# A change to a kernel

A Trainium2 kernel in Tile. Each change is traced through the code before it is run; then its result is given, and at the end why.

## The inputs

From the reference program:

~~~python
D_MODEL = 1024
BATCH = 1
SEQ = 512
DEPTH = 1
CHUNK = 64
MAX_STREAM_CHUNKS = 64
POOL_WINDOWS = (2, 4, 8, 16)
POOL_GROUPS = len(POOL_WINDOWS)
D_POOL = D_MODEL // 2
POOL_GW = D_POOL // POOL_GROUPS
D_CONV = D_MODEL // 2
CONV_WIDTH = 31
N_HEADS = 8
QK_NOPE = 64
QK_ROPE = 32
V_HEAD = 64
Q_LORA = 384
KV_LORA = 256
ROPE_THETA = 10000.0
Q_BLOCK = 128
N_BRANCH = 3
OFF_CONV = D_POOL
OFF_Q = OFF_CONV + 2 * D_CONV
OFF_KV = OFF_Q + Q_LORA
OFF_KR = OFF_KV + KV_LORA
OFF_GATE = OFF_KR + QK_ROPE
D_IN = OFF_GATE + N_BRANCH * D_MODEL
IN_SPLITS = (OFF_CONV, OFF_Q, OFF_KV, OFF_KR, OFF_GATE)
N_EXPERTS = 16
N_GROUPS = 4
EXPERTS_PER_GROUP = N_EXPERTS // N_GROUPS
TOPK_GROUPS = 1
TOP_K = 2
D_EXPERT = 512
MOE_BLOCK = 128
D_PLE = 256
DEEPNORM_ALPHA = (2 * DEPTH) ** 0.25
DEEPNORM_BETA = (8 * DEPTH) ** -0.25
LN_EPS = 1e-5
RMS_EPS = 1e-6
kernel_name = 'hybrid_pool_conv_mla_moe_deepnorm'
~~~

The reference program's inputs, by name, type and shape:

~~~text
x: float32 [1, 512, 1024]
p: float32 [1, 1, 512, 256]
positions: int32 [1, 512]
ln_in_g: float32 [1024]
ln_in_b: float32 [1024]
w_in: float32 [1, 1024, 5280]
b_gate: float32 [1, 3, 1024]
pool_w: float32 [1, 4, 128, 128]
pool_scale: float32 [1, 512]
pool_proj: float32 [1, 512, 1024]
conv_dw: float32 [1, 31, 512]
conv_b: float32 [1, 512]
conv_ln_g: float32 [1, 512]
conv_ln_b: float32 [1, 512]
conv_proj: float32 [1, 512, 1024]
q_norm_g: float32 [1, 384]
w_uq: float32 [1, 384, 768]
kv_norm_g: float32 [1, 256]
w_ukv: float32 [1, 256, 1024]
mla_proj: float32 [1, 512, 1024]
w_out: float32 [1, 1024, 1024]
ln1_g: float32 [1, 1024]
ln1_b: float32 [1, 1024]
w_router: float32 [1024, 16]
router_bias: float32 [16]
exp_w_up: float32 [1, 16, 1024, 1024]
exp_w_down: float32 [1, 16, 512, 1024]
ple_proj: float32 [1, 256, 1024]
ple_gate: float32 [1, 1024, 1024]
ln2_g: float32 [1, 1024]
ln2_b: float32 [1, 1024]
~~~

## The kernel

This version passes the check below. Parts that the changes do not touch are left out, as marked.

~~~python
import itertools
import math
from collections import deque
from contextlib import ExitStack
import concourse.bass as bass
import concourse.tile as tile
from concourse import mybir
from concourse._compat import with_exitstack
from concourse.masks import make_identity
F32 = mybir.dt.float32
F32R = mybir.dt.float32r
BF = mybir.dt.bfloat16
I32 = mybir.dt.int32
AF = mybir.ActivationFunctionType
OP = mybir.AluOpType
# ... lines 16 to 18 left out
P = 128
T = 512
D = 1024
KD = D // P
NT = T // P
NH = 8
E = 16
F = 512
CW = 31
ALPHA = 2.0 ** 0.25
LN_EPS = 1e-5
RMS_EPS = 1e-6
OFF_CONV = 512
# ... lines 32 to 38 stand in the diff
NR = 8
NS = 7
NR2 = 6
NR3 = 3
# ... lines 43 to 53 stand in the diff
def trunk_kernel(ctx: ExitStack, tc: tile.TileContext, a, out, dbg=None):
    nc = tc.nc
    dbg = dbg or {}
    def pool(stack, name, side="left", **kw):
        return stack.enter_context(tc.tile_pool(name=name, bufs=1, side=side, reuse_waits="tile", **kw))
    const = pool(ctx, "const")
    small = pool(ctx, "small")
# ... lines 61 to 67 stand in the diff
    h_d = dram.tile([T, D], F32, name="h_d")
    h1_d = dram.tile([T, D], F32, name="h1_d")
    mg_d = dram.tile([D, T], F32, name="mg_d")
    th_d = dram.tile([D, T], F32, name="th_d")
    acc_d = dram.tile([T + P, D], F32, name="acc_d")
    def unit(name, shape, dt=F32R):
        return gen.tile([P] + list(shape), dt, name=name, tag="u", bufs=NU)
    def punit(name, shape, dt=F32R):
        return pers.tile([P] + list(shape), dt, name=name, tag="v", bufs=NV)
    def runit(name, shape, dt=F32R):
        return right.tile([P] + list(shape), dt, name=name, tag="r", bufs=NR)
    def wide(name, n=T, dt=F32):
        return gen.tile([P, n], dt, name=name, tag="s", bufs=NS)
    def keep2k(name, n=T, dt=F32):
        return gen.tile([P, n], dt, name=name, tag="zc", bufs=6)
    def tiny(name, n, bufs=3, dt=F32):
        return small.tile([P, n], dt, name=name, bufs=bufs)
    def acc(name):
        return psum.tile([P, 512], F32, name=name, tag="acc", bufs=4)
    def trp(name, dt=F32):
        return psum.tile([P, 512], dt, name=name, tag="tr", bufs=2)
# ... lines 89 to 94 left out
    def wsrc(v, off, ld, nk, ncol):
        return bass.AP(tensor=v.tensor, offset=v.offset + off, ap=[[ld, P], [P * ld, nk], [1, ncol]])
    last_dve = [None]
    def split(raw, hi, lo, scale=None):
        if scale is None:
            nc.scalar.activation(hi, raw, AF.Copy)
            last_dve[0] = nc.vector.tensor_tensor(out=lo, in0=raw, in1=hi.bitcast(F32), op=OP.subtract)
        else:
            nc.scalar.activation(hi, raw, AF.Copy, scale=scale)
            last_dve[0] = nc.vector.scalar_tensor_tensor(out=lo, in0=raw, scalar=scale, in1=hi.bitcast(F32),
                                           op0=OP.mult, op1=OP.subtract)
    def mm3(o, lhs, rhs, first, last):
        nc.tensor.matmul(o, lhs[0], rhs[0], start=first, stop=False)
        nc.tensor.matmul(o, lhs[0], rhs[1], start=False, stop=False)
        nc.tensor.matmul(o, lhs[1], rhs[0], start=False, stop=last)
    ALL = slice(None)
    def pair(hl, *idx):
        return hl[0][idx], hl[1][idx]
    chunks = []
    ready, hls = {}, {}
    def want(key, name, off, ld, nk, ncol, alloc=None, gains=None):
        chunks.append((key, name, off, ld, nk, ncol, alloc, gains))
    raws = {}
    pg_hl = None
    emitted = [0]
    def raw_tile(key, shape):
        return gen.tile([P] + shape, F32, name="raw", tag="raw", bufs=3)
    def next_hl(nk, ncol):
        return [ring.tile([P, nk, ncol], F32R, name=n, tag=n, bufs=3) for n in ("whi", "wlo")]
    def emit_raw(i=None, alloc=None):
        i = len(raws) if i is None else i
        key, name, off, ld, nk, ncol = chunks[i][:6]
        pad = E if key[:2] == ("pg", 0) else 0
        raw = (alloc or raw_tile)(i, [nk, pad + ncol])
        if pad:
            nc.sync.dma_start(raw[:, :, :E], wsrc(a["w_router"], key[2] * 4 * P * E, E, nk, E))
        nc.sync.dma_start(raw[:, :, pad:], wsrc(a[name], off, ld, nk, ncol))
        raws[i] = raw
    def emit_chunk():
        i = emitted[0]
        emitted[0] += 1
        key, alloc, gains = chunks[i][0], chunks[i][6], chunks[i][7]
# ... lines 137 to 139 left out
        nk, ncol = raw.shape[1:]
# ... lines 141 to 153 left out
        ready[key] = hls[i] = hl
    def take(key, ahead=2):
        i = next(i for i, c in enumerate(chunks) if c[0] == key)
        while emitted[0] < min(i + 1 + ahead, half_chunks):
            emit_chunk()
        while len(raws) < min(i + 4, half_chunks):
            emit_raw()
        return ready.pop(key)
    def junk(n):
        return gen.tile([P, D], BF, name="jk", tag="fa", bufs=1)[:, :n]
    def layer_stats(x, n):
        s1 = tiny("s1", 1)
        jk = junk(n)
        nc.scalar.activation(jk, x, AF.Copy, accum_out=s1)
        nm = tiny("nm", 1)
# ... lines 169 to 172 left out
        ve = tiny("ve", 1)
        nc.vector.tensor_scalar(ve, s2, 1.0 / n, LN_EPS, op0=OP.mult, op1=OP.add)
        rs = tiny("rs", 1)
# ... lines 176 to 182 left out
    def load_gb(g, b, alloc, queue=nc.sync):
        r = []
        for n, v in (("lng", g), ("lnb", b)):
            t = alloc(n, [D], F32)
            queue.dma_start(t, bcast(v, 0, D))
            r.append(t)
        return r
# ... lines 190 to 198 left out
    for ch in '0g1b':
        if ch in "01":
            load_x(int(ch))
        else:
            t = punit("ln" + ch, [D], F32)
            nc.sync.dma_start(t, bcast(a["ln_in_" + ch], 0, D))
            gb_in.append(t)
    zb = wide("zb", dt=BF)
    nc.gpsimd.memset(zb, 0.0)
    ident = const.tile([P, P], F32, name="ident")
    make_identity(nc, ident)
    def spin(n):
        if n:
            o = acc("spin")
            for i in range(n):
                nc.tensor.matmul(o, zb[:, :P], zb, start=True, stop=True)
    W = [int(w) for w in '21,1'.split(',')]
    spin(W[0])
    mhalf = const.tile([P, 8], F32, name="mhalf")
    nc.vector.memset(mhalf, -0.5)
    warm = small.tile([P, 1], F32, name="warm", bufs=1)
    nc.scalar.activation(warm, mhalf[:, :1], AF.Copy)
    for m in range(4):
        for i, key in enumerate(("ca", "cg")):
            alloc = (lambda nk, nc_: [runit(f"wc{s}", [nk, nc_]) for s in range(2)]) if 3 <= 2 * m + i < 6 else None
            want((key, m), "w_in", OFF_CONV + 512 * i + P * m, D_IN, KD, P, alloc=alloc)
    for q in range(4):
        want(("lq", q), "w_in", OFF_Q + 2 * q * P * D_IN, D_IN, 2, 384,
             alloc=lambda nk, nc_: [punit(f"wlq{s}", [nk, nc_]) for s in range(2)])
    for q in range(3):
        want(("lk", q), "w_in", OFF_Q + 384 + 3 * q * P * D_IN, D_IN, min(3, KD - 3 * q), 288,
             alloc=lambda nk, nc_: [runit(f"wlk{s}", [nk, nc_]) for s in range(2)])
    def want_qkv(hf):
        want(("uq", hf, 0), "w_uq", 384 * hf, 768, 2, 384, gains=[("q_norm_g", 0), ("q_norm_g", 1)])
        want(("uq", hf, 1), "w_uq", 384 * hf + 2 * P * 768, 768, 1, 384, gains=[("q_norm_g", 2)])
# ... lines 234 to 237 left out
        want(("ukv", hf), "w_ukv", 512 * hf, D, 2, 512, gains=[("kv_norm_g", 0), ("kv_norm_g", 1)])
    EARLY = ['p2', 'q']
    def want_gate(br, m):
        want(("gl", br, m), "w_in", OFF_GATE + br * D + P * m, D_IN, KD, P)
# ... lines 242 to 250 left out
    def want_gates(br, proj):
        n = (len(EARLY), len(EARLY1), 0)[br]
        for m in range(KD):
            if m + n < KD:
                want_gate(br, m + n)
            if proj and m % 2 == 0:
                want(("pj", br, m // 2), proj, P * m, D, 4, 256)
    for m in range(4):
        want(("pu", m), "w_in", P * m, D_IN, KD, P)
        want_early(f"p{m}")
    want_qkv(0)
    want_early("k")
    want(("pw",), "pool_w", 0, P, 4, P)
    want_early("w")
    want_gates(0, "pool_proj")
    want_qkv(1)
    want_early1("k")
    want_gates(1, None)
    want_gates(2, "mla_proj")
    for m in range(0, KD, 2):
        want(("pj", 1, m // 2), "conv_proj", P * m, D, 4, 256)
    half_chunks = len(chunks)
# ... lines 273 to 282 stand in the diff
        for q in range(nk):
            want((part, e, n, q), {"xu": "exp_w_up", "xd": "exp_w_down"}[part],
                 e * 2 * nk * P * D + 2 * q * P * D + 512 * n, D, 2, 512)
    def want_down(e):
        for n in range(2):
            want_expert("xd", e, n)
    want_ple(0)
    want_ple(1)
    for n in range(2):
        want_expert("xu", 0, n)
# ... lines 293 to 304 stand in the diff
        else:
            load_x(int(ch))
    def new_T(name, alloc):
        return [[alloc(f"{name}{s}{q}", [2, T]) for q in range(KD // 2)] for s in range(2)]
    def kT_of(hl, k, cols):
        return hl[0][k // 2][:, k % 2, cols], hl[1][k // 2][:, k % 2, cols]
    def transpose_split(src, tt, hl, banks):
        for q in range(4):
            pp = banks[q]("tp")
            for k in range(2):
                nc.tensor.transpose(pp[:, sl(k)], src[:, sl(2 * q + k)], ident)
            split(pp[:, :256].rearrange("p (k c) -> p k c", k=2), hl[0][q][:, :, sl(tt)], hl[1][q][:, :, sl(tt)])
    def w_in_tile(o, w, cols=ALL):
        for k in range(KD):
            mm3(o[:, cols], pair(w, ALL, k, ALL), kT_of(hT, k, cols), k == 0, k == KD - 1)
    first = {}
    def spare(name):
        return psum.tile([P, 512], F32, name=name, tag="sc", bufs=2)
    PM = 1
    def start(n):
        for _ in range(n):
            i = len(first)
            key = chunks[i][0]
            ps = acc("c0") if i < 4 else spare("c0")
            w = take(key, 0)
# ... lines 330 to 333 left out
            for i, (u, v) in enumerate(((0, 0), (0, 1), (1, 0))):
                for k in range(KD):
                    nc.tensor.matmul(ps[:, :256], w[u][:, k, :], kT_of(hT, k, sl(0, 256))[v],
                                     start=i + k == 0, stop=i + k == KD + 1)
# ... lines 338 to 340 left out
    banks = {0: (trp, trp, spare, spare), 1: (acc, acc, trp, trp), 2: (trp, trp, spare, spare), 3: (trp,) * 4}
    for w in 's0 a00 s1 a10 a11 a01 h0 h1 T0 S1 T1 s2 c0 a20 c1 a21 s3 h2 a30 a31 T2 h3 T3 c2'.split():
        tt = int(w[1])
        if w[0] == "s":
            st[tt] = layer_stats(xt[tt], D)
# ... lines 346 to 349 left out
        elif w[0] == "T":
# ... lines 351 to 357 left out
    zs = [keep2k(f"z{m}", CW - 1 + T) for m in range(4)]
# ... lines 359 to 387 left out
    def vcol(name, i, half=False):
# ... lines 389 to 423 left out
    for m in range(4):
        pa = conv_tile(("ca", m))
        pg = conv_tile(("cg", m))
        th = wide("th")
        nc.scalar.activation(th, pg, AF.Tanh, scale=0.5)
# ... lines 429 to 431 left out
    def conv_norm():
        nrm = []
        for tt in range(NT):
# ... lines 435 to 437 left out
            nm, rs = layer_stats(pp, T)
# ... lines 439 to 444 left out
        for m in range(4):
# ... lines 446 to 448 left out
            th = wide("th")
# ... lines 450 to 469 left out
    for tt in range(NT):
# ... lines 471 to 507 left out
    nc.gpsimd.iota(rcnt, pattern=[[1, 16]], base=1, channel_multiplier=0,
                   allow_small_or_imprecise_dtypes=True)
# ... lines 510 to 542 left out
    for tt in range(NT):
# ... lines 544 to 547 left out
    def gate(br, m):
        ps = acc("gl")
        w_in_tile(ps, take(("gl", br, m)))
        th = wide("th")
        nc.scalar.activation(th, ps, AF.Tanh, scale=0.5, bias=vcol("b_gate", br * KD + m, True))
# ... lines 553 to 604 left out
        for tt in range(NT):
# ... lines 606 to 646 left out
        for tt in range(NT):
# ... lines 648 to 662 left out
    def attend(t, h, qp):
# ... lines 664 to 669 left out
            fas[h // 2] = gen.tile([P, T], F32, name="fa", tag="fa", bufs=1)
        fa = fas[h // 2]
        nk = 2 * qp + 2
# ... lines 673 to 675 left out
        for qb in (2 * qp, 2 * qp + 1):
            n = P * (qb + 1)
            nn = max(n, 256)
            ps = psum.tile([P, 512], F32, name="sc", tag="sc", bufs=2)
# ... lines 680 to 687 left out
            rs = tiny("rsm", 1)
# ... lines 689 to 697 left out
        po = psum.tile([P, 512], F32, name="po", tag="sc", bufs=2)
# ... lines 699 to 704 left out
        nc.vector.tensor_tensor(out=fa[pb:pb + 64, sl(qp, 256)], in0=po[0:64, :256], in1=tm[pb:pb + 64], op=OP.add)
        if j == 1 and qp == 1:
            i = h // 2
            if i % 2 == 0:
                att[i // 2] = [runit(f"att{s}", [2, T]) for s in range(2)]
            split(fa, att[i // 2][0][:, i % 2, :], att[i // 2][1][:, i % 2, :])
    mT = []
    wp = {}
    def project(br, m, src, th, part):
        if m % 2 == 0:
            wp[br] = take(("pj", br, m // 2))
        py = acc("y")
        for k in range(4):
            mm3(py, pair(wp[br], ALL, k, sl(m % 2)), (src(0, k), src(1, k)), k == 0, k == 3)
        nc.vector.scalar_tensor_tensor(out=th, in0=th, scalar=1.0, in1=py, op0=OP.add, op1=OP.mult)
        if part:
            pt_ = wide("part")
            nc.gpsimd.dma_start(pt_, mg_d[sl(m), :])
            nc.vector.tensor_tensor(out=th, in0=th, in1=pt_, op=OP.add)
# ... lines 724 to 729 left out
    pw = take(("pw",), 0)
# ... lines 731 to 733 left out
    for m in range(KD):
        attend(t0, m // 2, m % 2)
        if m + len(EARLY) < KD:
            ths[m + len(EARLY)] = gate(0, m + len(EARLY))
        th = ths[m]
        project(0, m, lambda s, k: pm[s][k // 2][:, k % 2, :], th, False)
        nc.gpsimd.dma_start(mg_d[sl(m), :], th)
# ... lines 741 to 743 left out
    for m in range(KD):
        attend(t1, 4 + m // 2, m % 2)
        if m + len(EARLY1) < KD:
            gate1(m + len(EARLY1))
        tap(TN[3][m])
    for m in range(KD):
        th = gate(2, m)
        project(2, m, lambda s, k: att[k // 2][s][:, k % 2, :], th, True)
        nc.gpsimd.dma_start(mg_d[sl(m), :], th)
# ... lines 753 to 760 left out
    mT = new_T("mT", runit)
    for m in range(KD):
        th = wide("thc")
        nc.gpsimd.dma_start(th, th_d[sl(m), :])
        project(1, m, lambda s, k: cvh[s][k // 2][:, k % 2, :], th, True)
        hi, lo = kT_of(mT, m, ALL)
        nc.scalar.activation(hi, th, AF.Copy, scale=0.5)
        nc.vector.scalar_tensor_tensor(out=lo, in0=th, scalar=0.5, in1=hi.bitcast(F32),
                                       op0=OP.mult, op1=OP.subtract)
    mix.close()
    manual = ExitStack()
# ... lines 772 to 780 stand in the diff
        return moe.tile([P, D], BF, name="jk", tag="s", bufs=4)[:, :n]
    def rt(n, *s, dt=F32):
        return moe.tile([P] + list(s), dt, name=n, bufs=1)
    raw_slots = deque([[pers, "v", NV, -1] for _ in range(NV)] + [[moe, "mr2", NR2, -1] for _ in range(NR2)])
    hl_slots = deque([(ring, ("whi", "wlo"), 3)] * 3 + [(moe, ("xhi", "xlo"), NP2)] * NP2)
    held = {"gb": True, "pg": True}
    late_raws = {next(i for i, c in enumerate(chunks) if c[0] == ("xu", 0, 0, q)): t
                 for q, t in enumerate(("xe0", "xe1", "ae", "yb"))}
    def raw_free():
        i = raw_slots[0][3]
        return not held[i] if i in held else i < emitted[0]
    def raw_tile(owner, shape, dt=F32):
        slot = raw_slots[0]
        raw_slots.rotate(-1)
        slot[3] = owner
        return slot[0].tile([P] + shape, dt, name="raw", tag=slot[1], bufs=slot[2])
    def next_hl(nk, ncol):
        pl, tags, n = hl_slots[0]
        hl_slots.rotate(-1)
        return [pl.tile([P, nk, ncol], F32R, name=t, tag=t, bufs=n) for t in tags]
    def prefetch():
        while raw_free():
# ... lines 803 to 808 stand in the diff
        advance(min(i + 1 + ahead, len(chunks)) - emitted[0])
        return ready.pop(key)
    def advance(n):
        for _ in range(n):
            emit_chunk()
            prefetch()
    def gather(si, xg):
        nc.gpsimd.indirect_dma_start(out=xg, out_offset=None, in_=h1_d[:, :],
                                     in_offset=bass.IndirectOffsetOnAxis(ap=si, axis=0),
                                     bounds_check=T - 1, oob_is_err=False)
        return xg
    first = emitted[0]
    while len(raws) < first + GB_AT:
        emit_raw()
    h1 = []
    for tt in range(NT):
        h1.append(resid.tile([P, D], F32, name=f"h1{tt}", bufs=1))
        nc.gpsimd.dma_start(h1[tt], h_d[sl(tt), :])
    gb1 = load_gb(a["ln1_g"], a["ln1_b"], lambda n, s_, dt: raw_tile("gb", s_))
    pg_hl = [raw_tile("pg", [4, PLO[1] + E], F32R) for _ in range(2)]
    pt = [wide(f"pt{j}").rearrange("p (t c) -> p t c", t=2) for j in range(2)]
# ... lines 830 to 832 left out
    rbias = rt("rbias", E)
    nc.sync.dma_start(rbias, bcast(a["router_bias"], 0, E))
    prefetch()
    h1T = [lunit(f"h1T{s_}", [KD, T]) for s_ in range(2)]
    pT = [lunit(f"pT{s_}", [2, T]) for s_ in range(2)]
    desc = rt("desc", E)
    nc.gpsimd.iota(desc, pattern=[[-1, E]], base=E, channel_multiplier=0, allow_small_or_imprecise_dtypes=True)
    tri = rt("tri", P, dt=BF)
    nc.gpsimd.memset(tri, 1.0)
    nc.gpsimd.affine_select(out=tri, in_=tri, compare_op=OP.is_gt, fill=0.0, base=0, pattern=[[1, P]],
                            channel_multiplier=-1)
    ones = rt("ones", P, dt=BF)
    nc.gpsimd.memset(ones, 1.0)
    tokid = rt("tokid", NT)
    nc.gpsimd.iota(tokid, pattern=[[P, NT]], base=-T, channel_multiplier=1, allow_small_or_imprecise_dtypes=True)
    slotf = rt("slotf", P)
    nc.gpsimd.iota(slotf, pattern=[[1, P]], base=0, channel_multiplier=0, allow_small_or_imprecise_dtypes=True)
    trash = rt("trash", 1)
    nc.gpsimd.iota(trash, pattern=[[0, 1]], base=0, channel_multiplier=1, allow_small_or_imprecise_dtypes=True)
    ps = {}
    def w_out_tiles(n, q, tt, w):
        for k in range(2):
            mm3(ps[n, tt], kT_of(mT, 2 * q + k, sl(tt)), pair(w, ALL, k, ALL), q == 0 and k == 0, q == 3 and k == 1)
    s1 = rt("s1h", NT, 2)
    def w_out_done(n, tt):
        hr = h1[tt][:, sl(n, 512)]
        nc.vector.scalar_tensor_tensor(out=hr, in0=hr, scalar=ALPHA, in1=ps[n, tt], op0=OP.mult, op1=OP.add,
                                       accum_out=s1[:, tt, n:n + 1])
    for tt in range(NT):
        ps[0, tt] = acc("wo")
    for q in range(4):
        w = take(("wo", 0, q), LA)
        for tt in range(NT):
            w_out_tiles(0, q, tt, w)
        if q == 1:
            for k in range(2):
                pp = trp("pp")
                for tt in range(NT):
                    nc.tensor.transpose(pp[:, sl(tt)], pt[tt // 2][:, tt % 2, sl(k)], ident)
                nc.scalar.activation(pT[0][:, k, :], pp, AF.Copy, scale=0.5)
                nc.vector.scalar_tensor_tensor(out=pT[1][:, k, :], in0=pp, scalar=0.5, in1=pT[0][:, k, :].bitcast(F32),
                                               op0=OP.mult, op1=OP.subtract)
    for tt in range(NT):
        w_out_done(0, tt)
    w2 = [take(("wo", 1, q), 4 - q) for q in range(4)]
    aff = rt("aff", NT, E)
    def norm_sums(tt):
        w_out_done(1, tt)
        nm = tiny("nm", 1)
        nc.vector.tensor_scalar(nm, s1[:, tt, 0:1], s1[:, tt, 1:2], -1.0 / D, op0=OP.add, op1=OP.mult)
        return nm
    def norm_scale(tt, nm):
        s2 = tiny("s2", 1)
        nc.scalar.activation(junk(D), h1[tt], AF.Square, bias=nm, accum_out=s2)
        nc.vector.scalar_tensor_tensor(out=h1[tt], in0=h1[tt], scalar=nm, in1=gb1[0], op0=OP.add, op1=OP.mult)
        ve = tiny("ve", 1)
        nc.vector.tensor_scalar(ve, s2, 1.0 / D, LN_EPS, op0=OP.mult, op1=OP.add)
        rs = tiny("rs", 1)
        nc.gpsimd.tensor_tensor(out=rs, in0=ve, in1=mhalf[:, :1], op=OP.pow)
        return rs
    def norm_shift(tt, rs):
        nc.vector.scalar_tensor_tensor(out=h1[tt], in0=h1[tt], scalar=rs, in1=gb1[1], op0=OP.mult, op1=OP.add)
        nc.gpsimd.dma_start(h1_d[sl(tt), :], h1[tt])
        dump("h1", tt, h1[tt])
    def h1_T(tt, bank=trp):
        for q in range(2):
            pp = bank("tp")
            for k in range(4):
                nc.tensor.transpose(pp[:, sl(k)], h1[tt][:, sl(4 * q + k)], ident)
            split(pp.rearrange("p (k c) -> p k c", k=4), h1T[0][:, sl(q, 4), sl(tt)], h1T[1][:, sl(q, 4), sl(tt)])
    pw_ = {}
    pgs = {}
    def ple_gate(q, tt, k0=0, k1=KD):
        n = PLO[q + 1] - PLO[q] + (E if q == 0 else 0)
# ... lines 907 to 915 stand in the diff
        if q == 0:
            nc.scalar.activation(aff[:, tt, :], pg[:, :E], AF.Tanh, scale=0.5)
            pg = pg[:, E:]
        nc.scalar.activation(th, pg, AF.Tanh, scale=0.5)
    def ple_proj(q, tt, pe):
        if ("pp", q) not in pw_:
            pw_["pp", q] = take(("pp", q))
        for k in range(2):
            mm3(pe, (pT[0][:, k, sl(tt)], pT[1][:, k, sl(tt)]), pair(pw_["pp", q], ALL, k, ALL), k == 0, k == 1)
    def ple_mm(q, tt, k0=0):
        ple_gate(q, tt, k0)
        n = PLO[q + 1] - PLO[q]
        th = moe.tile([P, n], F32, name="eth", bufs=3)
        ple_act(q, tt, th)
        pe = acc("pe") if q == 1 and tt < 2 else psum.tile([P, 512], F32, name="pe", tag="sc", bufs=2)
        ple_proj(q, tt, pe[:, :n])
        return q, tt, th, pe[:, :n]
    def ple_mul(th, pe):
        nc.vector.scalar_tensor_tensor(out=th, in0=th, scalar=1.0, in1=pe, op0=OP.add, op1=OP.mult)
    def ple_sum(q, tt, th):
        hr = h1[tt][:, PLO[q]:PLO[q + 1]]
        nc.vector.scalar_tensor_tensor(out=hr, in0=hr, scalar=ALPHA, in1=th, op0=OP.mult, op1=OP.add)
    def ple_add(q, tt, th, pe):
        ple_mul(th, pe)
        ple_sum(q, tt, th)
    def w_out_row(tt, qs):
        for q in qs:
            if q == 0:
                ps[1, tt] = psum.tile([P, 512], F32, name="wo", tag="sc", bufs=2)
# ... lines 945 to 955 left out
    advance(1)
    h1_T(1)
    rs = norm_scale(2, sums)
    w_out_row(3, range(1, 4))
    sums = norm_sums(3)
    norm_shift(2, rs)
    rs = norm_scale(3, sums)
    mrg.close()
    moer = pool(ctx, "moer", side="right")
    raw_slots.extendleft([[moer, "mr3", NR3, -1] for _ in range(NR3)])
    for i, t in late_raws.items():
        emit_raw(i, lambda i, shape: moer.tile([P] + shape, F32, name="raw", tag=t, bufs=1))
    advance(1)
    norm_shift(3, rs)
    held["gb"] = False
    prefetch()
    th0 = [wide("th0").rearrange("p (t c) -> p t c", t=2)[:, :, :PLO[1]] for _ in range(2)]
    ple_gate(0, 0)
    ple_act(0, 0, th0[0][:, 0])
    h1_T(2, acc)
    ple_gate(0, 1, 0, 4)
    h1_T(3)
    ple_gate(0, 1, 4)
    ple_act(0, 1, th0[0][:, 1])
    advance(2)
    ple_gate(0, 2)
# ... lines 982 to 1025 left out
    selm2 = rt("selm2", NT, E)
    nc.vector.scalar_tensor_tensor(out=selm2, in0=oh[0], scalar=-2e30, in1=selm, op0=OP.mult, op1=OP.add)
    first_max(selm2, E, "oh1", oh[1])
    ohb = rt("ohb", NT, E, dt=BF)
    nc.vector.tensor_tensor(out=ohb, in0=oh[0], in1=oh[1], op=OP.add)
    f0 = ple_mm(1, 0)
    ple_gate(1, 1)
    pps = trp("pos")
    for tt in range(NT):
# ... lines 1035 to 1037 left out
    wts = rt("wts", NT, 2)
    wsum = rt("wsum", NT)
    pk_ = rt("pk", NT, 2)
    prod = [rt(f"prod{c}", NT, E) for c in range(2)]
# ... lines 1042 to 1057 left out
    for c in range(2):
        nc.vector.tensor_tensor(out=rv[c][:, :, 1, :], in0=oh[c], in1=wts[:, :, c:c + 1].to_broadcast([P, NT, E]),
                                op=OP.mult)
        av = wide("av").rearrange("p (t s) -> p t s", t=NT)
        nc.vector.tensor_tensor(out=av, in0=slotf[:, None, :].to_broadcast([P, NT, P]),
                                in1=pk_[:, :, c:c + 1].to_broadcast([P, NT, P]), op=OP.is_equal)
        avs.append(av)
    for j in range(2):
        ple_mul(th0[j], pe0[j])
    f1 = ple_mm(1, 1, KD)
    ple_gate(1, 2, 0, 4)
    pslot = trp("slot")
    for c in range(2):
        for tt in range(NT):
            nc.tensor.matmul(pslot[:, :48], avs[c][:, tt, :], rv[c][:, tt].rearrange("p a e -> p (a e)"),
                             start=(c == 0 and tt == 0), stop=(c == 1 and tt == NT - 1))
    gidx = rt("gidx", E, dt=I32)
    nc.vector.tensor_scalar(gidx, pslot[:, :E], float(T), None, op0=OP.add)
    xg = moer.tile([P, D], F32, name="xg", tag="xg", bufs=1)
    nc.gpsimd.memset(xg, 0.0)
    gather(gidx[:, 0:1], xg)
    ple_add(*f0)
    f2 = ple_mm(1, 2, 4)
    ple_add(*f1)
    advance(1)
    for tt in range(NT):
        ple_sum(0, tt, th0[tt // 2][:, tt % 2])
    sv = rt("sv", 3, E)
    nc.vector.tensor_copy(sv.rearrange("p a e -> p (a e)"), pslot[:, :48])
    sif = rt("sif", E)
    nc.vector.tensor_scalar(sif, sv[:, 2, :], -1.0, 1.0, op0=OP.mult, op1=OP.add)
    nc.vector.scalar_tensor_tensor(out=sif, in0=sif, scalar=trash, in1=sv[:, 0, :], op0=OP.mult, op1=OP.add)
    sidx = rt("sidx", E, dt=I32)
    nc.vector.tensor_scalar(sidx, sif, float(T), None, op0=OP.add)
# ... lines 1092 to 1098 stand in the diff
        split(pp.rearrange("p (k c) -> p k c", k=4), xe[0][:, sl(q, 4), :], xe[1][:, sl(q, 4), :])
    def up_proj(xe, w_up, up, count):
        for _ in range(count):
            k, n, w = next(w_up)
            mm3(up[n], pair(xe, ALL, k, ALL), w, k == 0, k == KD - 1)
    def glu(up):
        s = wide("s")
# ... lines 1106 to 1116 stand in the diff
    def down_proj(ae, w_dn):
        dn = [psum.tile([P, 512], F32, name="dn", tag="sc", bufs=2) for _ in range(2)]
# ... lines 1119 to 1133 stand in the diff
        for q in range(first, last):
            w = take(key + (n, q), ahead)
            for k in range(2):
                yield 2 * q + k, n, pair(w, ALL, k, ALL)
    def row_stream(v, base, nk):
        for k in range(nk):
            raw = raw_tile(None, [2, 512])
            ix = small.tile([P, 1], I32, name="ix", bufs=4)
            nc.vector.tensor_scalar(ix, base, float(k * P), None, op0=OP.add)
            nc.gpsimd.indirect_dma_start(out=raw.rearrange("p n c -> p (n c)"), out_offset=None,
                                         in_=v.rearrange("l e k n -> (l e k) n"),
                                         in_offset=bass.IndirectOffsetOnAxis(ap=ix, axis=0))
            hl = next_hl(2, 512)
            split(raw, hl[0], hl[1])
            for n in range(2):
                yield k, n, pair(hl, ALL, n, ALL)
    def extra_block(i, cum, cume, eid, lane):
        def st(n, *s, dt=F32):
            return moe.tile([P] + list(s), dt, name=n, tag="x" + n, bufs=1)
# ... lines 1153 to 1165 left out
        pslot = trp("slot")
        for c in range(2):
            for tt in range(NT):
                hit = st("hit", E)
                nc.vector.tensor_tensor(out=hit, in0=oh[c][:, tt, :], in1=es, op=OP.mult)
                rv = st("rvx", 3)
                nc.vector.tensor_reduce(out=rv[:, 2:3], in_=hit, axis=AX.X, op=OP.add)
# ... lines 1173 to 1175 left out
                nc.vector.tensor_tensor(out=sp, in0=pk_[:, tt, c:c + 1], in1=shift, op=OP.subtract)
                av = wide("av")[:, :P]
                nc.vector.tensor_scalar(av, slotf, sp, None, op0=OP.is_equal)
                nc.tensor.matmul(pslot[:, :3], av, rv, start=(c == 0 and tt == 0), stop=(c == 1 and tt == NT - 1))
        sx = st("sx", 3)
        nc.vector.tensor_copy(sx, pslot[:, :3])
        sf = st("sf", 1)
        nc.vector.tensor_scalar(sf, sx[:, 2:3], -1.0, 1.0, op0=OP.mult, op1=OP.add)
        nc.vector.scalar_tensor_tensor(out=sf, in0=sf, scalar=trash, in1=sx[:, 0:1], op0=OP.mult, op1=OP.add)
        si = st("si", 1, dt=I32)
        nc.vector.tensor_scalar(si, sf, float(T), None, op0=OP.add)
        bu = st("bu", 1)
        nc.vector.tensor_scalar(bu, er[:, 0:1], float(D), lane, op0=OP.mult, op1=OP.add)
        bd = st("bd", 1)
        nc.vector.tensor_scalar(bd, er[:, 0:1], float(F), lane, op0=OP.mult, op1=OP.add)
        up = [acc("up") for _ in range(2)]
# ... lines 1192 to 1199 stand in the diff
        with tc.If(n_extra > 0, label="extra"):
            eid = rt("eid", E)
            nc.gpsimd.iota(eid, pattern=[[1, E]], base=0, channel_multiplier=0, allow_small_or_imprecise_dtypes=True)
            lane = rt("lane", 1)
            nc.gpsimd.iota(lane, pattern=[[0, 1]], base=0, channel_multiplier=1, allow_small_or_imprecise_dtypes=True)
            cume = rt("cume", E)
            nc.vector.tensor_copy(cume[:, 0:1], over[:, 0:1])
            for j in range(1, E):
                nc.vector.tensor_tensor(out=cume[:, j:j + 1], in0=cume[:, j - 1:j], in1=over[:, j:j + 1], op=OP.add)
            cum = rt("cum", E)
            nc.vector.tensor_tensor(out=cum, in0=cume, in1=over, op=OP.subtract)
            for i in range(7):
                extra_block(i, cum, cume, eid, lane)
    def final_loads():
        for tt in range(NT):
            nc.gpsimd.dma_start(h1[tt], acc_d[sl(tt), :], accum_op=OP.add)
    def up_part(e, n):
        if n == 0:
            ups[e] = [acc("up") for _ in range(2)]
# ... lines 1219 to 1280 stand in the diff
    pcn = trp("cnt")
    for tt in range(NT):
        nc.tensor.matmul(pcn[:, :E], ones, ohb[:, tt, :], start=tt == 0, stop=tt == NT - 1)
    over = rt("over", E)
    nc.vector.tensor_scalar(over, pcn[:, :E], 128.0, None, op0=OP.is_gt)
    for j in (2, 3):
        nc.vector.scalar_tensor_tensor(out=over, in0=pcn[:, :E], scalar=128.0 * j, in1=over, op0=OP.is_gt, op1=OP.add)
    nov = rt("nov", 2)
    nc.vector.tensor_reduce(out=nov[:, 0:1], in_=over, axis=AX.X, op=OP.add)
    nc.vector.tensor_scalar(nov[:, 1:2], nov[:, 0:1], 1.0, None, op0=OP.min)
    novi = rt("novi", 2, dt=I32)
    nc.vector.tensor_copy(novi, nov)
    up_part(0, 1)
    for e in range(E):
# ... lines 1295 to 1312 stand in the diff
            up_part(e + 1, 0)
# ... lines 1314 to 1380 stand in the diff
        'mla_proj', 'w_out', 'ln1_g', 'ln1_b', 'w_router', 'router_bias', 'exp_w_up', 'exp_w_down', 'ple_proj',
        'ple_gate', 'ln2_g', 'ln2_b']
def kernel(**inputs):
    import numpy as np
    import concourse.bacc as bacc
    from concourse.bass_utils import run_bass_kernel_spmd
    nc = bacc.Bacc("TRN2", target_bir_lowering=False, num_devices=1)
    arrays, aps = {}, {}
    for name in _INS:
        v = np.ascontiguousarray(inputs[name])
        arrays[f"in_{name}_dram"] = v
        aps[name] = nc.dram_tensor(f"in_{name}_dram", v.shape, mybir.dt.from_np(v.dtype), kind="ExternalInput").ap()
    out = nc.dram_tensor("out_0_dram", (1, T, D), F32, kind="ExternalOutput").ap()
# ... lines 1394 to 1397 left out
~~~

## The check

Each version is built for the chip and then run in the instruction-level simulator with its race detector on. The run must end, and the outputs must be finite and agree with the reference within bounds. A version can fail by a data race, a semaphore race, a deadlock, NaN or inf, wrong values, a read of memory that it has not written, or a refusal by the build. The simulator fills memory that was never written with NaN and refuses most reads of bytes that still belong to an earlier tile. Tile gives a tile its slot at its first write; tiles of one tag take their slots in the order in which the code first writes them, while other ready work may be reordered; a deadlock over slots is found when the kernel is built.

## Change 1, to the kernel above

~~~diff
--- before.py
+++ after.py
@@ -32,7 +32,8 @@
 OFF_Q = 1536
 OFF_GATE = 2208
 D_IN = 5280
-PLO = (0, 240, 502, 764, 1024)
+PLO = (0, 240, 512)
+HALF = 512
 NEG = -1e30
 NU = 13
 NV = 10
@@ -43,11 +44,9 @@
 NP2 = 1
 LA = 3
 TAP_LAG = 3
-AT = [int(c) for c in '3210222']
 GB_AT = 11
-PLE_AT = (4, 9)
-FINAL = ('f00 f10 f01 f11 f20 f21 f30 f31 b00 b01 a0 b10 b11 a1 s00 s01 p00 p01 b20 b21 a2 s10 s11 p10 t11 '
-         'b30 b31 a3 s20 s21 p20 t21 s30 p30 s31 t31')
+COUNT_AT = 9
+FINAL = ('dp', 'dp', 'dp', 'dd')
 def sl(i, n=P):
     return slice(i * n, (i + 1) * n)
 @with_exitstack
@@ -61,7 +60,7 @@
     ring = pool(ctx, "ring")
     psum = pool(ctx, "psum", space=PSUM)
     dram = pool(ctx, "dram", space=DRAM)
-    mix, mrg, late = ExitStack(), ExitStack(), ExitStack()
+    mix, mrg = ExitStack(), ExitStack()
     pers = pool(ctx, "pers")
     gen = pool(mix, "gen")
     right = pool(mrg, "right", side="right")
@@ -273,10 +272,12 @@
     for n in range(2):
         for q in range(4):
             want(("wo", n, q), "w_out", 2 * q * P * D + 512 * n, D, 2, 512)
+    PLK = (4, 3)
     def want_ple(q):
         n = PLO[q + 1] - PLO[q]
-        for j in range(2):
-            want(("pg", q, j), "ple_gate", PLO[q] + 4 * j * P * D, D, 4, n)
+        nk = PLK[q]
+        for j in range((KD + nk - 1) // nk):
+            want(("pg", q, j), "ple_gate", PLO[q] + nk * j * P * D, D, min(nk, KD - nk * j), n)
         want(("pp", q), "ple_proj", PLO[q], D, 2, n)
     def want_expert(part, e, n):
         nk = 4 if part == "xu" else 2
@@ -293,12 +294,16 @@
     for e in range(E):
         if e > 0:
             want_down(e - 1)
-        if e in PLE_AT:
-            want_ple(2 + PLE_AT.index(e))
         if e + 1 < E:
             for n in range(2):
                 want_expert("xu", e + 1, n)
     want_down(E - 1)
+    def late_tile(nk, ncol):
+        return [pers.tile([P, nk, ncol], F32R, name=n, tag="v", bufs=NV) for n in ("lhi", "llo")]
+    for q in range(4):
+        want(("lg", q), "ple_gate", HALF + 2 * q * P * D, D, 2, HALF, alloc=late_tile)
+    want(("lp",), "ple_proj", HALF, D, 2, HALF, alloc=late_tile)
+    N_LAST = 9
     for ch in 'w23':
         if ch == "w":
             emit_raw()
@@ -772,9 +777,8 @@
     manual.enter_context(tc.manual_schedule())
     resid = pool(ctx, "resid")
     moe = pool(ctx, "moe")
-    lateA = pool(late, "lateA")
     def lunit(name, shape, dt=F32R):
-        return lateA.tile([P] + list(shape), dt, name=name, bufs=1)
+        return moe.tile([P] + list(shape), dt, name=name, bufs=1)
     def wide(name, n=T, dt=F32):
         return moe.tile([P, n], dt, name=name, tag="s", bufs=4)
     def junk(n):
@@ -803,6 +807,11 @@
             i = next((i for i in range(emitted[0], len(chunks)) if i not in raws and i not in late_raws), None)
             if i is None:
                 return
+            if i == len(chunks) - N_LAST:
+                for slot in [s_ for s_ in raw_slots if s_[0] is pers]:
+                    raw_slots.remove(slot)
+                if not raw_free():
+                    return
             emit_raw(i)
     def take(key, ahead=0):
         i = next(i for i, c in enumerate(chunks) if c[0] == key)
@@ -907,9 +916,10 @@
         if k0 == 0:
             pgs[q, tt] = acc("plg")[:, :n]
         for k in range(k0, k1):
-            if ("pg", q, k // 4) not in pw_:
-                pw_["pg", q, k // 4] = take(("pg", q, k // 4))
-            mm3(pgs[q, tt], (h1T[0][:, k, sl(tt)], h1T[1][:, k, sl(tt)]), pair(pw_["pg", q, k // 4], ALL, k % 4, ALL),
+            j, i = divmod(k, PLK[q])
+            if ("pg", q, j) not in pw_:
+                pw_["pg", q, j] = take(("pg", q, j))
+            mm3(pgs[q, tt], (h1T[0][:, k, sl(tt)], h1T[1][:, k, sl(tt)]), pair(pw_["pg", q, j], ALL, i, ALL),
                 k == 0, k == KD - 1)
     def ple_act(q, tt, th):
         pg = pgs[q, tt]
@@ -1092,7 +1102,9 @@
     ple_add(*f2)
     ple_gate(1, 3, 0, 4)
     advance(1)
-    def flip(xg, q):
+    def gathered():
+        return [moer.tile([P, KD, P], F32R, name=f"xe{s_}", tag=f"xe{s_}", bufs=1) for s_ in range(2)]
+    def flip(xg, q, xe):
         pp = trp("tx")
         for k in range(4):
             nc.tensor.transpose(pp[:, sl(k)], xg[:, sl(4 * q + k)], ident)
@@ -1106,11 +1118,11 @@
         nc.scalar.activation(s, up[0], AF.Silu)
         nc.vector.tensor_tensor(out=s, in0=s, in1=up[1], op=OP.mult)
         return s
-    def act_T(s, pl=None):
+    def act_T(s, tag="ae"):
         pp = trp("ta")
         for k in range(4):
             nc.tensor.transpose(pp[:, sl(k)], s[:, sl(k)], ident)
-        ae = (pl or moer).tile([P, 2, 4, P], F32R, name="ae", tag="ae", bufs=1)
+        ae = moer.tile([P, 2, 4, P], F32R, name="ae", tag=tag, bufs=1)
         ae = [ae[:, s_] for s_ in range(2)]
         split(pp.rearrange("p (k c) -> p k c", k=4), ae[0], ae[1])
         return ae
@@ -1119,15 +1131,10 @@
         for k, n, w in w_dn:
             mm3(dn[n], pair(ae, ALL, k, ALL), w, k == 0, k == 3)
         return dn
-    def scatter(dn, wt, si, later=None):
-        yb = moer.tile([P, D], F32, name="yb", tag="yb", bufs=1)
+    def scatter(dn, wt, si, tag="yb"):
+        yb = moer.tile([P, D], F32, name="yb", tag=tag, bufs=1)
         for n in range(2):
             nc.scalar.activation(yb[:, sl(n, 512)], dn[n], AF.Copy, scale=wt)
-        if later is not None:
-            later.append((yb, si))
-            return
-        scatter_dma(yb, si)
-    def scatter_dma(yb, si):
         nc.gpsimd.indirect_dma_start(out=acc_d[:, :], out_offset=bass.IndirectOffsetOnAxis(ap=si, axis=0),
                                      in_=yb, in_offset=None, compute_op=OP.add)
     def stream(key, n, first, last, ahead=None):
@@ -1192,8 +1199,9 @@
         xg = raw_tile(None, [D])
         nc.gpsimd.memset(xg, 0.0)
         gather(si, xg)
+        xe = gathered()
         for q in range(2):
-            flip(xg, q)
+            flip(xg, q, xe)
         up_proj(xe, row_stream(a["exp_w_up"], bu, KD), up, 2 * KD)
         scatter(down_proj(act_T(glu(up)), row_stream(a["exp_w_down"], bd, 4)), sx[:, 1:2], si)
     def overflow(n_extra):
@@ -1219,62 +1227,32 @@
         for q in range(2):
             up_proj(xe, stream(("xu", e), n, 2 * q, 2 * q + 2, LA if e < E - 1 else 2), ups[e], 4)
             if n == 1 and e == 0:
-                flip(xg, q)
+                flip(xg, q, xe)
     def down_tiles():
         return [psum.tile([P, 512], F32, name="dn", tag="sc", bufs=2) for _ in range(2)]
     def down_part(dn, ae, e, n, q, ahead):
         for k, n, w in stream(("xd", e), n, q, q + 1, ahead):
             mm3(dn[n], pair(ae, ALL, k, ALL), w, k == 0, k == 3)
-    def down(ae, e):
+    def down(ae, e, tag="yb"):
         dn = down_tiles()
         for n in range(2):
             for q in range(2):
                 down_part(dn, ae, e, n, q, LA)
-        scatter(dn, sv[:, 1, e:e + 1], sidx[:, e:e + 1], later if e == E - 3 else None)
-    def weighted(dn, e, n):
-        i = e - E + 2
-        split(dn[n], yl[i][0][:, n, :], yl[i][1][:, n, :], sv[:, 1, e:e + 1])
-    later, gb2 = [], []
-    HOLD = 4
-    SCJ = 0
-    def last_scatter(j):
-        if j == SCJ:
-            if HOLD:
-                hold = tiny("hold", 1, 1)
-                nc.gpsimd.tensor_copy(hold, hls[emitted[0] - HOLD][0][:, 0, :1].bitcast(F32))
-            scatter_dma(*later.pop())
-            assert len(raws) == len(chunks)
-            gb2.extend(load_gb(a["ln2_g"], a["ln2_b"], punit))
-            for slot in [s_ for s_ in raw_slots if s_[0] is pers]:
-                raw_slots.remove(slot)
+        scatter(dn, sv[:, 1, e:e + 1], sidx[:, e:e + 1], tag)
     def last_downs(ae, s):
-        last_scatter(0)
-        e = E - 2
-        dn = down_tiles()
-        down_part(dn, ae, e, 0, 0, AT[0])
-        last_scatter(1)
-        down_part(dn, ae, e, 0, 1, AT[1])
-        last_scatter(2)
-        ae2 = act_T(s, lateB)
-        down_part(dn, ae, e, 1, 0, AT[2])
-        last_scatter(3)
-        down_part(dn, ae, e, 1, 1, AT[3])
-        last_scatter(4)
-        weighted(dn, e, 0)
-        advance(AT[4])
-        weighted(dn, e, 1)
-        advance(AT[5])
-        last_scatter(5)
-        e = E - 1
         dn = down_tiles()
         for n in range(2):
             for q in range(2):
-                down_part(dn, ae2, e, n, q, AT[6])
-            weighted(dn, e, n)
+                down_part(dn, ae, E - 2, n, q, LA)
+            if n == 0:
+                ae2 = act_T(s, "xg")
+        scatter(dn, sv[:, 1, E - 2:E - 1], sidx[:, E - 2:E - 1])
+        down(ae2, E - 1, "xe0")
+        advance(len(chunks) - emitted[0])
     ups = {}
-    xe = [moer.tile([P, KD, P], F32R, name=f"xe{s_}", tag=f"xe{s_}", bufs=1) for s_ in range(2)]
+    xe = gathered()
     for q in range(2):
-        flip(xg, q)
+        flip(xg, q, xe)
     gather(gidx[:, 1:2], xg)
     ple_add(*ple_mm(1, 3, 4))
     up_part(0, 0)
@@ -1295,18 +1273,13 @@
         s = glu(ups[e])
         if 0 < e < E - 1:
             for q in range(2):
-                flip(xg, q)
+                flip(xg, q, xe)
         if e + 2 < E:
             gather(gidx[:, e + 2:e + 3], xg)
         if 0 < e < E - 1:
             down(ae, e - 1)
         elif e == E - 1:
             last_downs(ae, s)
-        if e in PLE_AT:
-            for tt in range(NT):
-                ple_add(*ple_mm(2 + PLE_AT.index(e), tt))
-                if tt == 0:
-                    advance(1)
         if 0 < e < E - 1:
             ae = act_T(s)
         if e + 1 < E:
@@ -1314,67 +1287,56 @@
             if e == 0:
                 ae = act_T(s)
             up_part(e + 1, 1)
-        if e == PLE_AT[1]:
+        if 0 < e <= NT:
+            nc.gpsimd.tensor_scalar(h1[e - 1][:, HALF:], h1[e - 1][:, HALF:], ALPHA, None, op0=OP.mult)
+        if e == COUNT_AT:
             n_extra = nc.values_load(novi[0:1, 0:1], min_val=0, max_val=7)
             any_extra = nc.values_load(novi[0:1, 1:2], min_val=0, max_val=1)
             tc.mark_branch_hint_location("extra", any_extra, engines=mybir.ALL_ENGINES)
-            late.close()
-            lateB = pool(ctx, "lateB")
-            toks = wide("toks")
-            nc.gpsimd.iota(toks, pattern=[[1, T]], base=-T, channel_multiplier=0,
-                           allow_small_or_imprecise_dtypes=True)
-            hits = [lateB.tile([P, T], F32R, name=f"hit{i}", bufs=1) for i in range(2)]
-            for i in range(2):
-                nc.vector.tensor_scalar(hits[i], toks, sv[:, 0, E - 2 + i:E - 1 + i], None, op0=OP.is_equal)
-            yl = [[lateB.tile([P, 2, 512], F32R, name=f"yl{i}{s_}", bufs=1) for s_ in range(2)] for i in range(2)]
     manual.close()
     overflow(n_extra)
     manual.enter_context(tc.manual_schedule())
+    gb2 = load_gb(a["ln2_g"], a["ln2_b"], lambda n, s_, dt: raw_tile("gb2", s_))
     final_loads()
-    bank = iter("aaaattss")
-    po, ag, nm, rs, ft = {}, {}, {}, {}, {}
-    def final_psum(tt, n):
-        po[tt, n] = dict(a=acc, t=trp, s=spare)[next(bank)]("fin")
-    def combine(tt, n, i):
-        for s_ in range(2):
-            nc.tensor.matmul(po[tt, n], hits[i][:, sl(tt)], yl[i][s_][:, n, :], start=i + s_ == 0, stop=False)
-    def residual(tt, n):
-        nc.tensor.matmul(po[tt, n], ident, h1[tt][:, sl(n, 512)], start=False, stop=True)
-    def fin(tt, n):
-        final_psum(tt, n)
-        combine(tt, n, 0)
-        combine(tt, n, 1)
-        residual(tt, n)
-    bst = [rt(f"fb{tt}", 2, 6) for tt in range(NT)]
-    def stat(tt, n):
-        nc.vector.bn_stats(out=bst[tt][:, n, :], in_=po[tt, n])
-    def aggr(tt):
-        ag[tt] = rt(f"fa{tt}", 2)
-        nc.vector.bn_aggr(out=ag[tt], in_=bst[tt].rearrange("p n c -> p (n c)"))
+    lg = [ready.pop(("lg", q)) for q in range(4)]
+    lp = ready.pop(("lp",))
+    def late_embedding(tt):
+        pe = psum.tile([P, 512], F32, name="pe", tag="sc", bufs=2)
+        for k in range(2):
+            mm3(pe, (pT[0][:, k, sl(tt)], pT[1][:, k, sl(tt)]), pair(lp, ALL, k, ALL), k == 0, k == 1)
+        pg = acc("plg")
+        for k in range(KD):
+            mm3(pg, (h1T[0][:, k, sl(tt)], h1T[1][:, k, sl(tt)]), pair(lg[k // 2], ALL, k % 2, ALL),
+                k == 0, k == KD - 1)
+        th = wide("th")
+        nc.scalar.activation(th, pg, AF.Tanh, scale=0.5)
+        ple_mul(th, pe)
+        return th
+    def final_norm(tt, th):
+        x = [h1[tt][:, sl(n, HALF)] for n in range(2)]
+        bst = tiny("bst", 12).rearrange("p (n c) -> p n c", n=2)
+        nc.vector.bn_stats(out=bst[:, 0, :], in_=x[0])
+        nc.vector.tensor_tensor(out=x[1], in0=x[1], in1=th, op=OP.add)
+        nc.vector.bn_stats(out=bst[:, 1, :], in_=x[1])
+        ag = tiny("ag", 2)
+        nc.vector.bn_aggr(out=ag, in_=bst.rearrange("p n c -> p (n c)"))
         ve = tiny("ve", 1)
-        nc.vector.tensor_scalar(ve, ag[tt][:, 1:2], LN_EPS, None, op0=OP.add)
-        rs[tt] = rt(f"frs{tt}", 1)
-        nc.gpsimd.tensor_tensor(out=rs[tt], in0=ve, in1=mhalf[:, :1], op=OP.pow)
-    def half(tt, n):
-        if tt not in ft:
-            ft[tt] = moer.tile([P, D], F32, name="ft", tag=("xe0", "xe1", "xg", "ae")[tt], bufs=1)
-        return ft[tt][:, sl(n, 512)]
-    def scaled(tt, n):
-        nc.vector.scalar_tensor_tensor(out=half(tt, n), in0=po[tt, n], scalar=ag[tt][:, 0:1],
-                                       in1=gb2[0][:, sl(n, 512)], op0=OP.subtract, op1=OP.mult)
-    def shifted(tt, n):
-        hr = half(tt, n)
-        nc.vector.scalar_tensor_tensor(out=hr, in0=hr, scalar=rs[tt], in1=gb2[1][:, sl(n, 512)],
-                                       op0=OP.mult, op1=OP.add)
-        nc.sync.dma_start(out[sl(tt), sl(n, 512)], hr)
-    def shifted_p(tt, n):
-        hr = half(tt, n)
-        nc.scalar.activation(hr, hr, AF.Copy, scale=rs[tt])
-        nc.gpsimd.tensor_tensor(out=hr, in0=hr, in1=gb2[1][:, sl(n, 512)], op=OP.add)
-        nc.sync.dma_start(out[sl(tt), sl(n, 512)], hr)
-    FN = dict(f=fin, b=stat, a=aggr, s=scaled, t=shifted, p=shifted_p)
-    for w in FINAL.split():
-        FN[w[0]](*map(int, w[1:]))
+        nc.vector.tensor_scalar(ve, ag[:, 1:2], LN_EPS, None, op0=OP.add)
+        rs = tiny("rs", 1)
+        nc.gpsimd.tensor_tensor(out=rs, in0=ve, in1=mhalf[:, :1], op=OP.pow)
+        for n in (1, 0):
+            nc.vector.scalar_tensor_tensor(out=x[n], in0=x[n], scalar=ag[:, 0:1], in1=gb2[0][:, sl(n, HALF)],
+                                           op0=OP.subtract, op1=OP.mult)
+        for n in (1, 0):
+            if FINAL[tt][n] == "p":
+                nc.scalar.activation(x[n], x[n], AF.Copy, scale=rs)
+                nc.gpsimd.tensor_tensor(out=x[n], in0=x[n], in1=gb2[1][:, sl(n, HALF)], op=OP.add)
+            else:
+                nc.vector.scalar_tensor_tensor(out=x[n], in0=x[n], scalar=rs, in1=gb2[1][:, sl(n, HALF)],
+                                               op0=OP.mult, op1=OP.add)
+            nc.sync.dma_start(out[sl(tt), sl(n, HALF)], x[n])
+    for tt in range(NT):
+        final_norm(tt, late_embedding(tt))
     manual.close()
 _INS = ['x', 'p', 'positions', 'ln_in_g', 'ln_in_b', 'w_in', 'b_gate', 'pool_w', 'pool_scale', 'pool_proj',
         'conv_dw', 'conv_b', 'conv_ln_g', 'conv_ln_b', 'conv_proj', 'q_norm_g', 'w_uq', 'kv_norm_g', 'w_ukv',
~~~

### Trace

1. Hunks in order.
- Constants: `PLO` has two pieces (240 and 272 columns); `HALF`, `COUNT_AT` and a per-row `FINAL` are new; `AT` and `PLE_AT` go.
- `late` stack removed.
- Wants: piece 1 of `ple_gate` comes in three chunks (3, 3, 2 k-tiles); five chunks `lg` 0..3 and `lp` end the list, their split tiles in pers tag "v".
- `lunit` allocates in moe.
- `prefetch` drops the pers raw slots at `len(chunks) - N_LAST`.
- `ple_gate` uses `divmod(k, PLK[q])`.
- `gathered`, `flip(xg, q, xe)`, `act_T(s, tag)`, `scatter(..., tag)`: moer tags xe0, xe1, xg, ae, yb.
- `last_downs`: experts 14 and 15 scatter like the others; `hits`, `yl`, `lateB` removed.
- Expert loop: GpSimd multiplies `h1[e-1][:, HALF:]` by ALPHA.
- Tail: gb2 in raw slots, `late_embedding`, `final_norm`; small tags bst and ag.

2. Widths. Do the new chunks fit 4 KiB slots? pg 0 raw: 4×(16+240) = 1024 floats. pg 1: 3×272 = 816. pp 1: 2×272 = 544. `lg` and `lp`: 2×512 = 1024. All fit. `divmod` at k=0, 5, 7 gives (0,0), (1,2), (2,1), and the third chunk has min(3, 8-6) = 2 k-tiles. Columns 0..240..512 plus 512..1024 cover D.

3. Space. `h1T` is 2×16 KiB and `pT` 2×4 KiB; they move from lateA to moe unchanged. The lateB tiles vanish. `eth` grows 32 B in each of three buffers; bst and ag add 288 B to small, and the fb, fa, frs tiles go. Growth is small and the total cannot be formed.

4. Do the last raws find slots? The last nine chunks are `xd` 15 (2×2), four `lg` and one `lp`, so N_LAST = 9 is the first `xd` 15 chunk, L. At L the 19 slots hold raws L-19..L-1. All pers entries leave; 6 mr2 and 3 mr3 remain in oldest-first order. `if not raw_free(): return` covers an unfree head. Once chunk L-1 is emitted, every remaining slot is free, and `advance` calls `prefetch` after each chunk, so raw L exists before chunk L is emitted. The nine slots hold exactly the last nine raws.

5. Late split tiles: 5 chunks × 2 = 10 tiles, NV = 10. Their first writes come at chunk len-5, after every pers raw (index below L) was split. gb2 no longer uses `punit`. Ten slots serve ten tiles that live to the end, and nothing asks for an eleventh.

6. Rotating split slots: can the extra pg chunk block them? There are four slots: `[(ring...)] * 3 + ... * NP2`. `w2` takes four wo chunks with pg(0,0) ahead, so pg(0,0) should sit in `pg_hl`; the deciding lines of `emit_chunk` are left out. With A..D in rotation: pg(0,1) A, pp 0 B, pg(1,0) C, pg(1,1) D, pg(1,2) A, pp 1 B, xu000 C, xu001 D. Before the change xu000 fell on B.
The first `advance(1)` after `ple_add(*f1)` now writes xu000 into C, while `ple_gate(1, 3, 0, 4)` further down still reads pg(1,0). Is that a cycle? The ScalarE split waits for those PE matmuls, and VectorE waits behind it with its `lo`. The matmuls need `h1T`, pg(1,0), pg(1,1) and an acc bank. The acc order is plg10, pe10, plg11, pe11, plg12, plg13; plg13 needs a free acc bank, and at the latest that of pe10 is freed by `ple_add(*f0)`, which precedes that advance on VectorE. pe12 is in "sc". So PE goes on without the blocked split, and xu000 follows.

7. The second `advance(1)` writes xu001 into D, still read by `ple_mm(1, 3, 4)` at k = 4, 5. PE first runs two flips. tx0 takes the bank of "pos", tx1 that of `pslot`, whose last reader `nc.vector.tensor_copy(sv...)` waits behind the xu000 split, hence only on matmuls of step 6 that lie earlier on PE. The flips need no third "tr" bank, so PE reaches k = 4, 5 without the flips' own splits. pe13 takes an "sc" bank, freed by `ple_add(*f2)` ahead of the second advance. No cycle on per-engine queues. These are waits against program order across engines; whether `manual_schedule` keeps one order over all engines is not printed. The stated behaviour lets other ready work go on.

8. late_raws: xu000 and xu001 raws lie in tags xe0 and xe1, so they must be split before `flip` writes `gathered()`. `ple_mm(1, 0)` forces chunks through pp 1 by `take`, and two advances follow, so both are emitted first. xu002 and xu003 (ae, yb) go to A and B in `up_part(0, 0)`, after pg(1,2) and pp 1 were last used.

9. Expert loop. e=0: up 1, `ae` for 0. e=7: down 6, ae 7, up 8. e=15: `ae` belongs to 14; `last_downs` computes 14, then `ae2` in tag "xg". The last read of `xg` is the flip at e=14 (gather 15 was issued at e=13), so that slot is free. `yb` in xe0 waits for `up_part(15, 1)`, already consumed by `glu`. Both are 4 KiB. Chunk order down 14, down 15, lg, lp matches the takes; `advance(len(chunks) - emitted[0])` emits the rest.

10. Overflow: `gathered()` inside the branch takes xe0 after expert 15's scatter; raw tiles come from the nine slots, all consumed by then. gb2 takes two afterwards, before any reader.

11. Values. `ple_sum` applies ALPHA to columns 0..511 only; GpSimd applies it to 512..1023 once per row at e = 1..4, legal on SBUF. `h1T` was split earlier and h1_d written earlier, so neither sees the factor. Then acc_d is added with experts 14 and 15 included, and `th` = (tanh+1)·pe, with `pT` halved, goes to x[1] before its `bn_stats`. (x-mean)·g, then ·rs+b is the norm. `FINAL[tt][n]` has n = 0, 1. The first half's statistics are complete, since its PLE came in early.

12. Operands: `bn_stats` on 512 columns, 6 outputs each, 12 aggregated. ScalarE takes `scale=rs`, a [P,1] operand; the Trainium skill's ScalarE page allows per-partition scale. GpSimd touches SBUF only, and the PSUM page's ban for it is kept. pe and pg lie in separate banks, 512 fp32 each. The accumulating loads run from GpSimd, as the DMA page requires, and Tile orders them behind the scatters to acc_d and the ALPHA writes.

13. Weighing: no race, unwritten read or wrong term was found. The riskiest new access is xu000's split into the slot of pg(1,0), closed by an acc bank for plg13 being free earlier, at the latest through `ple_add(*f0)`. A slot deadlock at build is the leading alternative. The forecast is a pass.

Verdict before the run: it passes the check (chance of passing: 73 in 100).

### Result

The version passed the check.

## Why change 1 passed

A near version deadlocked:

~~~text
DeadlockException: Deadlock detected!
Tile yb_8112 (needed by I-8113, InstActivation from kernel.py::1135) is waiting for a slot of tag 'xe0' of pool 'moer' (bufs=1); all of that tag's slots are held by xe0_5165.
If the tiles on a line above must be live at the same time, raise bufs= for their tag or give some of them another tag.
  line 1353, in kernel: with tile.TileContext(nc) as tc:
~~~

From that version to this one:

~~~diff
--- before.py
+++ after.py
@@ -1103,5 +1103,7 @@
     ple_gate(1, 3, 0, 4)
     advance(1)
-    def flip(xg, q):
+    def gathered():
+        return [moer.tile([P, KD, P], F32R, name=f"xe{s_}", tag=f"xe{s_}", bufs=1) for s_ in range(2)]
+    def flip(xg, q, xe):
         pp = trp("tx")
         for k in range(4):
@@ -1198,6 +1200,7 @@
         nc.gpsimd.memset(xg, 0.0)
         gather(si, xg)
+        xe = gathered()
         for q in range(2):
-            flip(xg, q)
+            flip(xg, q, xe)
         up_proj(xe, row_stream(a["exp_w_up"], bu, KD), up, 2 * KD)
         scatter(down_proj(act_T(glu(up)), row_stream(a["exp_w_down"], bd, 4)), sx[:, 1:2], si)
@@ -1225,5 +1228,5 @@
             up_proj(xe, stream(("xu", e), n, 2 * q, 2 * q + 2, LA if e < E - 1 else 2), ups[e], 4)
             if n == 1 and e == 0:
-                flip(xg, q)
+                flip(xg, q, xe)
     def down_tiles():
         return [psum.tile([P, 512], F32, name="dn", tag="sc", bufs=2) for _ in range(2)]
@@ -1248,7 +1251,7 @@
         advance(len(chunks) - emitted[0])
     ups = {}
-    xe = [moer.tile([P, KD, P], F32R, name=f"xe{s_}", tag=f"xe{s_}", bufs=1) for s_ in range(2)]
+    xe = gathered()
     for q in range(2):
-        flip(xg, q)
+        flip(xg, q, xe)
     gather(gidx[:, 1:2], xg)
     ple_add(*ple_mm(1, 3, 4))
@@ -1271,5 +1274,5 @@
         if 0 < e < E - 1:
             for q in range(2):
-                flip(xg, q)
+                flip(xg, q, xe)
         if e + 2 < E:
             gather(gidx[:, e + 2:e + 3], xg)
~~~

The riskiest place is expert 15's output in `down(ae2, E - 1, "xe0")`. Its `yb` reuses tag "xe0", which has `bufs=1`, so the tile holding that slot must be released first. Tile releases a tile only after all its accessors, including those written later in the code.

In the near version, `xe` was made once, and `flip(xg, q)` and `up_proj` in `extra_block` used that same tile. `overflow(n_extra)` is written after the last scatter, so `xe0` still had accessors behind the `yb` that needed its slot. The message says this: `yb_8112` waits for tag 'xe0', held by `xe0_5165`. It does not name the later accessor, but in the code only `extra_block` uses `xe` after that `yb`, and the edit that cured it gives that function tiles of its own. It does not matter whether the branch would run, because the build finds the cycle.

Here `xe = gathered()` inside `extra_block` makes fresh tiles, and `flip(xg, q, xe)` writes the ones it is given. The outer `xe` is last read in `up_part(15, 1)`, before `yb`; the branch's tiles come after `yb`. The release rule comes from the Tile description, the single slot from the code and the message.

On a chip. No chip run of this version is shown, and a pass in the simulator leaves that open.

The trace in hindsight. No step's conclusion proves false here, but details are off without effect. Step 9 puts `ae2` after expert 14, while the code makes it between that expert's two halves (`if n == 0`). Step 7 has pe13 wait for `ple_add(*f2)`, but with two "sc" banks and pe12 the tile written just before, pe13 needs only the bank of the tile before pe12. Steps 9 and 10 decided it: the outer `xe` ends at `up_part(15, 1)`, and "`gathered()` inside the branch takes xe0 after expert 15's scatter". They did not say that a shared `xe` would have lived on into `overflow`, which is the near fault. Step 13 ranked xu000's split as the riskiest access; no run shown points there. Step 6 rested on left-out lines for pg(0,0) and for the number of chunks emitted earlier, and step 7 left open how `manual_schedule` orders the engines. The pass settles that the build finds no slot deadlock in this version, and that the space, which step 3 could not total, fits.

To carry over. When a change gives a new tile the tag of an older one with `bufs=1`, find the older tile's last accessor in code order, including helpers called later and conditional blocks; unless it is ready work that Tile may reorder ahead, it must come before the new tile's first write.
